# A change to a kernel

A Trainium2 kernel in Tile. Each change is traced through the code before it is run; then its result is given, and at the end why.

## The inputs

From the reference program:

~~~python
D_MODEL = 1024
BATCH = 1
SEQ = 256
DEPTH = 2
CHUNK = 64
HG_HEADS = 4
HG_DK = 128
HG_W = HG_HEADS * HG_DK
RET_HEADS = 4
RET_DK = 128
RET_DV = 256
RET_QK = RET_HEADS * RET_DK
RET_V = RET_HEADS * RET_DV
ML_HEADS = 4
ML_DK = 128
ML_DV = 256
ML_QK = ML_HEADS * ML_DK
ML_V = ML_HEADS * ML_DV
CONV_W = 4
D_FF = 4 * D_MODEL
EPS = 1e-6
GATE_CAP = 15.0
ROPE_BASE = 10000.0
N_EVEN = (DEPTH + 1) // 2
N_ODD = DEPTH // 2
EVEN_IN = 4 * HG_W + 2 * RET_QK + 2 * RET_V
EVEN_OUT = HG_W + RET_V
ODD_IN = 2 * ML_QK + 2 * ML_V + 2 * ML_HEADS
DEPTH_2 = 1
N_HEADS = 8
HEAD_DIM = 128
ATTN_WIDTH = N_HEADS * HEAD_DIM
CONV_WIDTH = 1024
CONV_K = 3
MOBA_BLOCK = 256
MOBA_TOPK = 3
Q_CHUNK = 8
N_BUCKETS = 32
MAX_DISTANCE = 128
IN_WIDTHS = (ATTN_WIDTH, ATTN_WIDTH, ATTN_WIDTH, ATTN_WIDTH,
             CONV_WIDTH, CONV_WIDTH, CONV_WIDTH, CONV_WIDTH,
             D_MODEL, D_MODEL)
IN_COLS = sum(IN_WIDTHS)
IN_OFFSETS = tuple(int(o) for o in np.cumsum(IN_WIDTHS)[:-1])
def setup_inputs(seed=0):
    out = dict(first_inputs(seed))
    for name, value in second_inputs(seed + 1).items():
        if name != "x":
            out[name + "_2"] = value
    return out
def setup_inputs(seed=0):
    import zlib
    import numpy as np
    out = dict(_drawn_inputs(seed))
    spreads = {}
    factors = {'hg_lower_bound': 2.934,
     'od_conv_b': 7.458,
     'norm_g_2': 8.0,
     'rel_bias_2': 64.0,
     'w_o_attn_2': 3.774}
    for name, (base, spread) in spreads.items():
        noise = np.random.default_rng([zlib.crc32(name.encode()), seed]).standard_normal(out[name].shape)
        drawn = base * np.exp(spread * noise) if base else spread * noise
        out[name] = __import__('jax').numpy.asarray(drawn.astype(out[name].dtype))
    for name, factor in factors.items():
        out[name] = (out[name] * factor).astype(out[name].dtype)
    return out
~~~

## The kernel

This version passes the check below. Parts that the changes do not touch are left out, as marked.

~~~python
import math
from contextlib import ExitStack
import numpy as np
import concourse.bass as bass
import concourse.tile as tile
from concourse import mybir
from concourse._compat import with_exitstack
F32 = mybir.dt.float32
F32R = mybir.dt.float32r
U32 = mybir.dt.uint32
AF = mybir.ActivationFunctionType
ALU = mybir.AluOpType
# ... lines 13 to 17 left out
NU = 8
RB = 5
# ... lines 20 to 24 left out
LAST = -1.0
# ... lines 26 to 31 left out
        self.done = False
class Sched:
# ... lines 34 to 36 left out
        self.E = {"a": 0.0, "v": 0.0, "g": 0.0, "p": 0.0}
        self.W = {}
# ... lines 39 to 67 left out
    def op(self, e, cost, writes=(), reads=()):
        st = self.E[e]
        if e != "p":
            st = max(st, self.t - 3000.0)
        for ap in reads:
            nm, lo, hi = self.span(ap)
            for l, h, t, w in self.W.get(nm, ()):
                if l < hi and lo < h:
                    st = max(st, t + self.lat(w, e))
        for ap in writes:
            nm, lo, hi = self.span(ap)
            for tab in (self.W, self.R):
                for l, h, t, w in tab.get(nm, ()):
                    if l < hi and lo < h:
                        st = max(st, t + self.lat(w, e))
# ... lines 83 to 91 left out
        self.E[e] = f
# ... lines 93 to 96 left out
    def reuse(self, tag, bufs, ap):
        ring = self.ring.setdefault(tag, [])
        ring.append(ap)
        if len(ring) > bufs:
            old = ring.pop(0).tensor.name
            acc = self.W.get(old, []) + self.R.get(old, [])
# ... lines 103 to 105 left out
        self.W[nm] = self.W.get(nm, []) + [(lo, hi, t, "d")]
    def start(self, gen):
        j = Job(gen)
        self.jobs.append(j)
        if self.cur is None:
            self.step(j)
        return j
# ... lines 113 to 131 left out
    def finish(self, j):
        while not j.emitted:
            self.t = max(self.t, min(k.wake for k in self.jobs))
            self.run()
# ... lines 136 to 158 left out
def tile_model(ctx: ExitStack, tc: tile.TileContext, I: dict, out: bass.AP, stop=None):
    nc = tc.nc
    sc = Sched()
    cpool = ctx.enter_context(tc.tile_pool(name="const", bufs=1))
    pool = ctx.enter_context(tc.tile_pool(name="work", bufs=1))
    psum = ctx.enter_context(tc.tile_pool(name="psum", bufs=4, space=bass.MemoryType.PSUM))
# ... lines 165 to 172 left out
    def s4(dt=F32, n=1024):
        return pool.tile([128, n], dt, tag="s4", bufs=10, name=nm("s4_"))
    def s2(dt=F32, n=512):
        return pool.tile([128, n], dt, tag="s2", bufs=8, name=nm("s2_"))
    def small(n=8):
        return pool.tile([128, 16], F32, tag="sm", bufs=24, name=nm("sm_"))
    def mmb():
        t = psum.tile([128, 512], F32, tag="mm", bufs=4, name=nm("mm_"))
        sc.reuse("mm", 4, t)
        return t
    def axb():
        t = psum.tile([128, 512], F32, tag="ax", bufs=4, name=nm("ax_"))
        sc.reuse("ax", 4, t)
        return t
# ... lines 187 to 193 left out
    def A(o, i, f=AF.Copy, **kw):
        c = fs(i) / 1.2 + 90
        ptr = [kw[k] for k in ("bias", "scale") if isap(kw.get(k))]
        acc = [kw["accum_out"]] if isap(kw.get("accum_out")) else []
        c += 93 * len(ptr) + 93 * len(acc)
        if f in TABLES and TABLES[f] != sc.table:
            sc.table = TABLES[f]
            c += 1283
        sc.op("a", c, [o] + acc, [i] + ptr)
        nc.scalar.activation(o, i, f, **kw)
    def tt(o, a, b, op, e="v"):
        sc.op(e, fs(o) * (1.0417 if e == "v" else 2.1) + 70, [o], [a, b])
        (nc.vector if e == "v" else nc.gpsimd).tensor_tensor(out=o, in0=a, in1=b, op=op)
    def ts(o, a, s1, s2_, op0, op1=None, e="v"):
        ptr = [k for k in (s1, s2_) if isap(k)]
        sc.op(e, fs(o) * (0.55 if e == "v" else 1.1) + 70 + 40 * len(ptr), [o], [a] + ptr)
        kw = {} if op1 is None else {"op1": op1}
        (nc.vector if e == "v" else nc.gpsimd).tensor_scalar(
            out=o, in0=a, scalar1=s1, scalar2=s2_, op0=op0, **kw)
    def stt(o, a, s, b, op0, op1, **kw):
        sc.op("v", fs(o) * 1.0417 + 70 + (60 if isap(s) else 0), [o], [a, b] + ([s] if isap(s) else []))
        nc.vector.scalar_tensor_tensor(out=o, in0=a, scalar=s, in1=b, op0=op0, op1=op1, **kw)
    def rec(o, i):
        sc.op("v", fs(i) * 6.3 + 60, [o], [i])
        nc.vector.reciprocal(o, i)
# ... lines 219 to 224 left out
    def mm(o, l, r, start, stop_, c):
        sc.op("p", c, [o], [l, r])
        nc.tensor.matmul(o, l, r, start=start, stop=stop_)
# ... lines 228 to 234 left out
    def load(o, i, q=None):
        sc.came(o, max(sc.E["p"], 0.0) + 4000.0)
        (q or nc.sync).dma_start(o, i)
    x = cpool.tile([128, 2, D], F32, name="x")
    ident = cpool.tile([128, 128], F32, name="ident")
    epst = cpool.tile([128, 1], F32, name="epst")
    ones = cpool.tile([128, 128], F32R, name="ones")
    vec_in = pool.tile([84, 128], F32, tag="s2", bufs=8, name="vec_in")
    vec = cpool.tile([128, 84], F32, name="vec")
# ... lines 244 to 247 left out
    gml = cpool.tile([128, 256], F32, name="gml")
    xr = I["x"][0].rearrange("(t p) d -> p t d", p=128)
    for h in range(2):
        load(x[:, 0, h * 512:(h + 1) * 512], xr[:, 0, h * 512:(h + 1) * 512])
    nc.vector.memset(epst, EPS)
    def gain(ap, q=None):
        t = s4()
        load(t, ap.partition_broadcast(128), q)
        return t
    ng = I["norm_g"]
    G = {("g", 0, 0): gain(ng[0, 0])}
    load(ident, I["k_ident"])
    units = []
    prog = []
    marks = {}
    def unit(ap):
        units.append(ap)
        return len(units) - 1
    def U(uid, fn, cost):
# ... lines 267 to 273 stand in the diff
    order = []
    def emit_load():
        k = st["load"]
        kind, val = order[k]
        t = pool.tile([128, 1024], F32, tag="raw", bufs=RB, name=nm("raw_"))
        src = units[val] if kind == "w" else val[0]
        if len(src.shape) == 3:
            load(t.rearrange("p (a c) -> p a c", a=src.shape[1]), src)
        else:
            load(t, src)
        raws[k] = t
        free = st["done"][k - RB] if k >= RB else 0.0
        st["dma"] = max(st["dma"], free + 2000.0) + 1480.0
        st["arrive"].append(st["dma"])
        sc.W[t.tensor.name] = [(0, 1024, st["dma"], "d")]
        st["load"] += 1
    def emit_split():
        k = st["split"]
        kind, val = order[k]
# ... lines 293 to 298 stand in the diff
            tt(u[:, 1, :], t, u[:, 0, :].bitcast(F32), ALU.subtract, "g" if fg < fv + POOL_BIAS else "v")
            tiles[val] = u
            st["live"] += 1
        else:
            val[1](t)
        st["done"].append(max(sc.E["v"], sc.E["a"] + 1300.0))
        st["split"] += 1
    def pump():
        while True:
            k = st["split"]
            if st["load"] < len(order) and st["load"] < k + RB:
                emit_load()
                continue
            if k >= len(order):
                return
            if order[k][0] == "w" and st["live"] >= NU:
                return
            if order[k][0] == "w" and due[order[k][1]] - st["at"] > LEAD:
                if st["arrive"][k] > sc.t + 300 or sc.E["a"] > sc.t + 800 or \
                        min(sc.E["v"], sc.E["g"] + 1100.0) > sc.t + 500:
                    return
            elif st["arrive"][k] > sc.t + 1500:
                return
            emit_split()
    sc.pump = pump
    def need(uid):
        while uid not in tiles:
            if st["load"] <= st["split"]:
                emit_load()
            emit_split()
    def run_prog():
        last = {}
        for i, s_ in enumerate(prog):
            if s_[0] == "u":
                last[s_[1]] = i
        at = 0.0
        for k, uid, fn, c in prog:
            if k == "u":
                due.setdefault(uid, at)
            at += c
        for i, (k, uid, fn, c) in enumerate(prog):
            if k == "f":
                fn()
            else:
                need(uid)
                fn(tiles[uid])
# ... lines 345 to 350 stand in the diff
        hi, lo = act.l(0, T, kt), act.l(1, T, kt)
        mm(ps, hi, u[:, 0, off:off + 512], start, False, 216.3)
        mm(ps, hi, u[:, 1, off:off + 512], False, False, 216.3)
        mm(ps, lo, u[:, 0, off:off + 512], False, stop_, 216.3)
    def mmB(ps, act, kt, u, off, start, stop_):
        wh, wl = u[:, 0, off:off + 128], u[:, 1, off:off + 128]
        mm(ps, wh, act.r(0, kt), start, False, 109.0)
        mm(ps, wh, act.r(1, kt), False, False, 109.0)
        mm(ps, wl, act.r(0, kt), False, stop_, 109.0)
    def units1(w, c0, k0=0, nk=8):
        return [unit(w[(k0 + 2 * j) * 128:(k0 + 2 * j + 2) * 128, c0:c0 + 512]
                     .rearrange("(a p) c -> p a c", p=128)) for j in range(nk // 2)]
    def units2(w, k0, nk):
        return [unit(w[(k0 + j) * 128:(k0 + j + 1) * 128, 0:1024]) for j in range(nk)]
    def blockA(w, c0, act, evac, alloc=None):
        us = units1(w, c0)
        ps = {}
        def fn(j):
            def g(u):
                for T in range(2):
                    if j == 0:
                        ps[T] = (alloc or mmb)()
# ... lines 373 to 377 left out
        F(lambda: evac(ps))
    def blockA_half(w, c0, act, evac):
        us = units1(w, c0)
        for T in range(2):
            ps = {}
            def fn(j, T=T, ps=ps):
                def g(u):
                    if j == 0:
                        ps[0] = mmb()
# ... lines 387 to 391 left out
            F(lambda T=T, ps=ps: evac(T, ps[0]))
    def stagA(wcs, act, evac, before=None):
        us = [units1(w, c) for w, c in wcs]
        for T in range(2):
            if before is not None:
                F(lambda T=T: before(T))
            for b in range(2):
                ps = {}
                def fn(j, T=T, b=b, ps=ps):
                    def g(u):
                        if j == 0:
                            ps[0] = mmb()
                        for a in range(2):
                            mmA(ps[0], act(), T, 2 * j + a, u, a * 512, j == 0 and a == 0, j == 3 and a == 1)
                    return g
                for j in range(4):
                    U(us[b][j], fn(j), 1300.0)
                F(lambda T=T, b=b, ps=ps: evac(T, b, ps[0]))
    def blockB(w, c0, act, evac, alloc=None, nk=8):
        us = units1(w, c0, 0, nk)
        ps = []
# ... lines 413 to 424 left out
    def junk():
        return pool.tile([128, 512], F32, tag="junk", bufs=1, name=nm("junk_"))
# ... lines 427 to 439 left out
    def to_act(src, act, T, k0, n):
        pt = axb()
        for j in range(n):
            tr(pt[:, j * 128:(j + 1) * 128], src[:, j * 128:(j + 1) * 128], ident)
        p3 = pt[:, :n * 128].rearrange("p (k c) -> p k c", k=n)
        A(act.w(0, T, k0, n), p3)
        tt(act.w(1, T, k0, n), p3, act.w(0, T, k0, n).bitcast(F32), ALU.subtract)
    def pre(T, g, act, shift=None, wait=0.0):
        if wait:
            yield wait
        s_ = Stat()
        s_.first(x[:, T, 0:512])
        rs = s_.second(x[:, T, 512:1024])
        hb, at = [], []
# ... lines 454 to 460 left out
        for h in range(2):
            yield (at[h],)
            to_act(hb[h], act, T, h * 4, 4)
        yield LAST
    def post(T, st_, yb, g):
        rs = st_.second(yb[1])
        for h in range(2):
            c = slice(h * 512, h * 512 + 512)
            t = s2()
            stt(t, yb[h], rs, g[:, c], ALU.mult, ALU.mult)
            tt(x[:, T, c], x[:, T, c], t, ALU.add, "g" if h == 0 else "v")
        yield
    def chain(T, st_, yb, gpost, gpre, act, shift=None):
        yield from post(T, st_, yb, gpost)
        if gpre is not None:
            yield from pre(T, gpre() , act(), shift() if shift else None)
    class Stage:
        def __init__(self):
            self.job = {}
            self.act = None
        def get(self):
            if self.act is None:
                self.act = new_act8()
            return self.act
        def before(self, T):
            sc.finish(self.job[T])
# ... lines 487 to 489 left out
    def out_stag(us, act_of, nxt, gpost, gpre, shift=None, ybanks=None, first=True):
        n = len(us)
        yb = ybanks if ybanks is not None else {}
        for T in range(2):
            st_ = []
            for h, j in row_order(n):
                def g(u, T=T, h=h, j=j):
                    if first and j == 0:
                        yb[T, h] = mmb()
                    act, kt = act_of(j)
                    mmA(yb[T, h], act, T, kt, u, h * 512, first and j == 0, j == n - 1)
                U(us[j], g, 650.0)
                if (h, j) == (0, n - 1):
                    def f0(T=T, st_=st_):
                        st_.append(Stat())
# ... lines 505 to 510 stand in the diff
    w_ev = I["ev_w_in"][0]
    h0 = Stage()
    E1 = {}
    def setup():
        nc.vector.memset(ones.bitcast(F32), 1.0)
        A(small()[:, 0:1], epst, AF.Sqrt)
        warm = axb()
        for _ in range(WARM):
            nc.tensor.matmul(warm.rearrange("p (a c) -> p a c", a=4), ones, bc(ones, 4), start=True, stop=True)
        sc.t = 1200.0 + WARM * 427.0
        for _ in range(2):
            emit_load()
        load(x[:, 1, :], xr[:, 1, :])
        for T in range(2):
            h0.job[T] = sc.start(pre(T, G["g", 0, 0], h0.get(), wait=3000.0 * T))
    def small_loads():
        rows = [(I["hg_lower_bound"], 12), (I["od_conv_w"][0], 32), (I["od_conv_b"], 8),
                (I["conv_w_2"][0], 24), (I["c_2"], 8)]
        o = 0
        for ap, n in rows:
            load(vec_in[o:o + n, :], ap.rearrange("a (b p) -> (a b) p", p=128), nc.gpsimd)
            o += n
        E1["masks"] = s4().rearrange("p (l c) -> p l c", l=8)
        load(E1["masks"], I["k_masks"], nc.gpsimd)
        load(ghg, I["ev_hg_norm_g"][0].partition_broadcast(128), nc.gpsimd)
        load(gret, I["ev_ret_norm_g"][0].partition_broadcast(128), nc.gpsimd)
        load(gml, I["od_ml_norm_g"][0].partition_broadcast(128), nc.gpsimd)
    F(setup)
    def vec_job():
        pt = axb()
        tr(pt[:, 0:84], vec_in, ident[0:84, 0:84])
        A(vec, pt[:, 0:84])
        e = small(16)
        m = small()
        tt(m[:, 0:4], vec[:, 0:4], vec[:, 4:8], ALU.max)
        tt(m[:, 0:4], m[:, 0:4], vec[:, 8:12], ALU.max)
        tt(e[:, 0:12].rearrange("p (a b) -> p a b", a=3), vec[:, 0:12].rearrange("p (a b) -> p a b", a=3),
           bc(m[:, 0:4], 3), ALU.subtract)
        A(e[:, 0:12], e[:, 0:12], AF.Exp)
        tt(m[:, 0:4], e[:, 0:4], e[:, 4:8], ALU.add)
        tt(m[:, 0:4], m[:, 0:4], e[:, 8:12], ALU.add)
        rec(m[:, 4:8], m[:, 0:4])
        tt(lbv[:, 0:4], e[:, 0:4], m[:, 4:8], ALU.mult)
        ts(lbv[:, 4:8], lbv[:, 0:4], -1.0, 1.0, ALU.mult, ALU.add)
# ... lines 555 to 576 left out
    def ev_f(ps):
        def job():
            KQ, QP = a8(), a8()
            E1["KQ"], E1["QP"] = KQ, QP
            sf = s4()
            nc.gpsimd.memset(QP[:, 0:1024], 0.0)
            for i in range(2):
                A(sf[:, i * 512:i * 512 + 512], ps[i], AF.Sigmoid)
            for h in range(4):
                c = slice(h * 256, h * 256 + 256)
                ts(sf[:, c], sf[:, c], lbv[:, 4 + h:5 + h], lbv[:, h:h + 1], ALU.mult, ALU.add)
            ts(KQ[:, 0:1024], sf, -1.0, 1.0, ALU.mult, ALU.add)
            yield
            A(QP[:, 1024:2048], sf, AF.Ln)
            yield LAST
        E1["fjob"] = sc.start(job())
    blockB(w_ev, 512, h0.get, ev_f)
    def ev_q(ps):
        def job():
            s_ = s4()
            for i in range(2):
                A(s_[:, i * 512:i * 512 + 512], ps[i], AF.Sigmoid)
                tt(E1["KQ"][:, 1024 + i * 512:1536 + i * 512], ps[i], s_[:, i * 512:i * 512 + 512], ALU.mult)
            yield
            yield from hgrn()
        sc.finish(E1["fjob"])
        E1["hg"] = sc.start(job())
    def hgrn():
# ... lines 605 to 607 left out
        for T in range(2):
# ... lines 609 to 616 left out
        def part(t, o):
            return lambda h, T: t[:, o + h * 256 + T * 128:o + h * 256 + T * 128 + 128]
        for T in range(2):
            masked(7, T, part(KQ, 0), part(KQ, 1024))
        yield
        for l in range(8):
            h = 1 << l
            gn = 512 // h
            E = s4()
# ... lines 626 to 647 left out
        for T in range(2):
            po = axb()
# ... lines 650 to 678 left out
    def rope_evac(key):
        def evac(ps):
            def job():
                dst = s4()
                E1[key] = dst
                for T in range(2):
                    p3 = ps[T].rearrange("p (h c) -> p h c", h=4)
                    m1, m2 = s2(), s2()
                    a3, b3 = (m.rearrange("p (h c) -> p h c", h=4) for m in (m1, m2))
                    cs, sn = (E1[k][:, T * 128:T * 128 + 128] for k in ("cos", "sin"))
                    tt(a3, p3, bc(cs, 4), ALU.mult)
                    tt(b3[:, :, 0:64], p3[:, :, 64:128], bc(sn[:, 0:64], 4), ALU.mult)
                    tt(b3[:, :, 64:128], p3[:, :, 0:64], bc(sn[:, 64:128], 4), ALU.mult)
                    tt(m1, m1, m2, ALU.add, "g")
                    yield
                    pt = axb()
                    for h in range(4):
                        tr(pt[:, h * 128:h * 128 + 128], m1[:, h * 128:h * 128 + 128], ident)
                    A(dst[:, T * 512:T * 512 + 512], pt)
                yield LAST
# ... lines 699 to 702 left out
    def ret_scores():
        def job():
            q4, k4 = (E1[k].rearrange("p (t h c) -> p t h c", t=2, h=4) for k in ("rq", "rk"))
            S0 = s4()
            S1 = s2()
            dec = E1["decay"].rearrange("p (h t) -> p h t", h=4)
            for i in range(2):
                sp = axb()
                for h in range(2):
                    mm(sp[:, h * 256:h * 256 + 256], k4[:, 0, 2 * i + h, :], q4[:, :, 2 * i + h, :], True, True, 432.0)
                tt(S0[:, i * 512:i * 512 + 512], sp, E1["decay"][:, i * 512:i * 512 + 512], ALU.mult)
            sp = axb()
            for h in range(4):
                mm(sp[:, h * 128:h * 128 + 128], k4[:, 1, h, :], q4[:, 1, h, :], True, True, 216.0)
            tt(S1.rearrange("p (h c) -> p h c", h=4), sp.rearrange("p (h c) -> p h c", h=4), dec[:, :, 0:128], ALU.mult)
            E1["S0"], E1["S1"] = S0, S1
            yield LAST
# ... lines 720 to 735 left out
    def ret_out(b):
        def job():
            S0, S1 = E1["S0"], E1["S1"]
            for T in range(2):
                po = axb()
# ... lines 741 to 762 left out
    def ret_g(b):
        def evac(ps):
            def job():
                sg = [s2(), s2()]
                for T in range(2):
                    A(sg[T], ps[T], AF.Sigmoid)
                for T in range(2):
                    tt(sg[T], ps[T], sg[T], ALU.mult)
                    tt(sg[T], sg[T], E1["o", T, b], ALU.mult)
                    yield
                    to_act(sg[T], E1["act_r"], T, 4 * b, 4)
                yield LAST
# ... lines 775 to 797 left out
    for T in range(2):
# ... lines 799 to 806 left out
    m0 = Stage()
    out_stag(us_r, lambda j: (E1["act_r"], j), m0, lambda: G["g", 0, 1], lambda: G["g", 0, 2], ybanks=yb0, first=False)
    marks["s3"] = (len(prog), m0)
    def mlp(l, stage, nxt, gpost, gpre, shift=None, ada=None):
# ... lines 811 to 816 left out
        def evac_a(T, b, ps):
            def job():
                if T == 0:
                    Z[b] = z_tile(b)
                r, s_ = s2(), s2()
                A(r, ps, AF.Relu)
                tt(s_, r, r, ALU.mult)
                yield
                pt = axb()
                for j in range(4):
                    tr(pt[:, j * 128:j * 128 + 128], s_[:, j * 128:j * 128 + 128], ident)
                p3 = pt.rearrange("p (k c) -> p k c", k=4)
                hi, lo = (Z[b].p[i][:, :, T * 128:T * 128 + 128] for i in range(2))
                A(hi, p3)
                tt(lo, p3, hi.bitcast(F32), ALU.subtract)
                yield LAST
            zj[b, T] = sc.start(job())
        def evac_b(b):
            def evac(ps):
                def job():
                    Z[b] = z_tile(b)
                    for i in range(2):
                        r, s_ = s2(), s2()
                        A(r, ps[i], AF.Relu)
                        tt(s_, r, r, ALU.mult)
                        hi, lo = (Z[b].p[k][:, 2 * i:2 * i + 2, :].rearrange("p k c -> p (k c)") for k in range(2))
                        A(hi, r, AF.Square)
                        tt(lo, s_, hi.bitcast(F32), ALU.subtract)
                    yield LAST
                zj[b, 0] = zj[b, 1] = sc.start(job())
            return evac
        yb = {}
        def w2_block(b):
            us = units2(w2, 4 * b, 4)
            F(lambda: (sc.finish(zj[b, 0]), sc.finish(zj[b, 1])))
            for j in range(4):
                def g(u, j=j):
                    for T in range(2):
                        for h in range(2):
                            if b == 0 and j == 0:
                                yb[T, h] = mmb()
                            mmA(yb[T, h], Z[b], T, j, u, h * 512, b == 0 and j == 0, False)
                U(us[j], g, 2600.0)
        stagA([(w1, 0), (w1, 512)], stage.get, evac_a, stage.before)
        for b in range(2, 8):
            blockB(w1, b * 512, stage.get, evac_b(b), axb)
            if b == 3:
                F(gains([k for k in (gpost, gpre) if k is not None]))
# ... lines 865 to 872 stand in the diff
    mlp(0, m0, o_in, ("g", 0, 3), ("g", 1, 0))
    marks["m0"] = (len(prog), o_in)
    w_od = I["od_w_in"][0]
    E2 = {}
    def od_v(T, b, ps):
        if b == 0:
            E2["v", T] = s4(n=1028)
# ... lines 880 to 891 stand in the diff
            tt(gw[:, 1, :, c], s_, gw[:, 0, :, c].bitcast(F32), ALU.subtract)
        E2["mneg"] = s2()[:, 0:256]
# ... lines 894 to 902 stand in the diff
        pg = axb()
        act = o_in.get()
        for kt in range(8):
            for i, (a, b) in enumerate(((0, 0), (1, 0), (0, 1))):
                mm(pg[0:36, 0:256], gw[:, a, kt, :], act.r(b, kt), kt == 0 and i == 0, kt == 7 and i == 2, 109.0)
        def job():
            rows = [s2() for _ in range(4)]
            ig, z, e, u, B, M, a, lf = (rows[i // 2][0:4, (i % 2) * 256:(i % 2) * 256 + 256] for i in range(8))
            A(ig, pg[0:4, 0:256], AF.Tanh, bias=gb[0:4, 1:2], scale=1.0 / 15.0)
            A(z, pg[32:36, 0:256], AF.Tanh, bias=gb[32:36, 1:2], scale=1.0 / 15.0)
            ts(ig, ig, 15.0, None, ALU.mult)
            ts(z, z, 15.0, None, ALU.mult)
            stt(e, z, -1.0, z, ALU.mult, ALU.min)
            yield
            A(e, e, AF.Exp)
            ts(u, e, 1.0, None, ALU.add)
            ts(lf, u, 1.0, None, ALU.subtract)
            tt(lf, e, lf, ALU.subtract)
            A(u, u, AF.Ln)
            tt(lf, lf, u, ALU.add)
            ts(z, z, 0.0, None, ALU.min)
            tt(lf, z, lf, ALU.subtract)
            nc.vector.memset(z, 1.0)
            sc.op("v", 700.0, [B], [lf])
            nc.vector.tensor_tensor_scan(out=B, data0=z, data1=lf, initial=0.0, op0=ALU.mult, op1=ALU.add)
            tt(a, ig, B, ALU.subtract)
            sc.op("v", 700.0, [M], [a])
            nc.vector.tensor_tensor_scan(out=M, data0=a, data1=a, initial=0.0, op0=ALU.max, op1=ALU.max)
            ts(ig, M, -1.0, None, ALU.mult)
            tt(B, ig, B, ALU.subtract)
            yield
            A(B, B, AF.Exp)
            yield
            pc = axb()
            for T in range(2):
                for i, src in enumerate((a, B)):
                    tr(pc[:, T * 8 + i * 4:T * 8 + i * 4 + 4], src[:, T * 128:T * 128 + 128], ident[0:4, 0:4], 64.0)
            col = pool.tile([128, 16], F32, tag="col", name="col")
            cp(col, pc[:, 0:16])
            E2["col"] = col
            E2["negM"] = ig
            mneg, sel = E2["mneg"], E2["sel"]
            yield
            for i in range(2):
                pm = axb()
                for k in range(2):
                    h = 2 * i + k
                    mm(pm[:, k * 256:k * 256 + 256], sel[:, h * 128:h * 128 + 128], ig, True, True, 432.0)
                W0 = s2()
                if i == 0:
                    E2["W1t"] = s2()
                W1 = E2["W1t"][:, i * 256:i * 256 + 256]
                for k in range(2):
                    h = 2 * i + k
                    stt(W0[:, k * 256:k * 256 + 256], pm[:, k * 256:k * 256 + 256], col[:, h:h + 1], mneg,
# ... lines 958 to 994 stand in the diff
                E2[key] = y
                yield LAST
            E2[key + "job"] = sc.start(job())
        return evac
    blockB(w_od, 0, o_in.get, od_qk("q", 0, 1.0))
    def od_k_evac(ps):
        od_qk("k", 4, 128.0 ** -0.5)(ps)
        E2["act"] = new_act8()
        def job():
            while not (E2["qjob"].done and E2["kjob"].done and E2["gjob"].done):
# ... lines 1005 to 1010 stand in the diff
            sp = axb()
            for kk in range(2):
                h = 2 * i + kk
                mm(sp[:, kk * 256:kk * 256 + 256], k[:, h * 256:h * 256 + 128], q[:, h * 256:h * 256 + 256],
                   True, True, 432.0)
            tt(E2["W0", i], sp, E2["W0", i], ALU.mult)
            sp = axb()
            for kk in range(2):
                h = 2 * i + kk
                mm(sp[:, kk * 128:kk * 128 + 128], k[:, h * 256 + 128:h * 256 + 256],
                   q[:, h * 256 + 128:h * 256 + 256], True, True, 216.0)
            tt(E2["W1", i], sp[:, 0:256], E2["W1", i], ALU.mult)
# ... lines 1023 to 1033 stand in the diff
                mm(p_[:, 0:257], E2["W0", i][:, kk * 256:kk * 256 + 128], vv[0], True, True, 434.0)
# ... lines 1035 to 1069 stand in the diff
    def od_act(j):
        return E2["act"], j
    def od_out():
# ... lines 1073 to 1079 stand in the diff
                        yb[T, h] = mmb()
                    mmA(yb[T, h], E2["act"], T, j, u, h * 512, j == 0, j == 7)
                U(us_o[j], g, 650.0)
                if (h, j) == (0, 7):
                    def f0(T=T, st_=st_):
                        st_.append(Stat())
                        st_[0].first(yb[T, 0])
                    F(f0)
            def f1(T=T, st_=st_):
# ... lines 1089 to 1094 stand in the diff
    ada_units = [(k, c) for k in range(8) for c in range(3)]
    def ada_use(k, c):
# ... lines 1097 to 1131 stand in the diff
    w_in = I["w_in_2"][0]
    E3 = {}
    stop3 = len(prog)
    marks["m1"] = (len(prog), y_in)
    def l3_v(T, b, ps):
        if b == 0:
            E3["v", T] = s4()
        A(E3["v", T][:, b * 512:b * 512 + 512], ps)
    def bias_load():
        E3["oh"] = oh = s2()[:, 0:384]
        E3["rb"] = rb = small()[:, 0:8]
        E3["bm"] = bm = s2()[:, 0:384]
        load(oh[0:32, :], I["k_onehot"], nc.gpsimd)
        load(rb[0:32, :], I["rel_bias_2"], nc.gpsimd)
        load(bm[0:8, :], I["k_bmask"], nc.gpsimd)
    F(bias_load)
    stagA([(w_in, 2048), (w_in, 2560)], y_in.get, l3_v, y_in.before)
    def bias_job():
        oh, rb, bm = E3["oh"], E3["rb"], E3["bm"]
        pb = axb()
        mm(pb[0:8, 0:384], rb[0:32, 0:8], oh[0:32, :], True, True, 640.0)
        tt(bm[0:8, :], pb[0:8, 0:384], bm[0:8, :], ALU.add)
        scr = dram.tile([8, 128, 384], F32, name="scr")
        load(scr, bm[0:8, None, :].to_broadcast([8, 128, 384]))
        E3["bias"] = a8().rearrange("p (h c) -> p h c", h=8)
        load(E3["bias"], bass.AP(tensor=scr.tensor, offset=scr.offset + 127,
                                 ap=[[383, 128], [128 * 384, 8], [1, 256]]))
        yield LAST
    def silu_fm(ps, dst):
        for i in range(2):
            c = slice(i * 512, i * 512 + 512)
            A(dst[:, c], ps[i], AF.Sigmoid)
            tt(dst[:, c], ps[i], dst[:, c], ALU.mult)
    def l3_g(b):
        def evac(ps):
            E3["g", b] = s4()
# ... lines 1168 to 1171 left out
    for b in range(2):
        blockB(w_in, 3072 + 512 * b, y_in.get, l3_g(b))
# ... lines 1174 to 1186 left out
    def attn(b, prev, ps):
# ... lines 1188 to 1194 left out
        po = None
        for hh in range(4):
# ... lines 1197 to 1221 left out
            if hh % 2 == 0:
                po = axb()
# ... lines 1224 to 1236 left out
    def conv_half(b):
# ... lines 1238 to 1242 left out
        def cx(ps):
            def job():
# ... lines 1245 to 1267 left out
        def cg(ps):
            def job():
                g = s4()
                t_ = a8(F32R)
                act = Act(t_[:, 0:1024], t_[:, 1024:2048], "kt", 4)
                E3["cT", b] = act
                silu_fm(ps, g)
                for i in range(2):
                    c = slice(i * 512, i * 512 + 512)
                    tt(g[:, c], g[:, c], K["y"][:, c], ALU.mult)
                    k0 = 2 * i
                    hi, lo = (act.p[n][:, k0:k0 + 2, :].rearrange("p k c -> p (k c)") for n in range(2))
                    A(hi, g[:, c])
                    tt(lo, g[:, c], hi.bitcast(F32), ALU.subtract)
                yield LAST
# ... lines 1283 to 1301 left out
    def wo_conv(b):
        def evac(ps):
            def job():
                if b == 0:
                    E3["mT"] = Act(a8(F32R), a8(F32R), "kt", 8)
                ma, mc = E3["ma", b], E3["mc", b]
                for i in range(2):
                    c = slice(i * 512, i * 512 + 512)
                    tt(mc[:, c], ps[i], mc[:, c], ALU.mult)
                    tt(ma[:, c], ma[:, c], mc[:, c], ALU.add)
                    k0 = 4 * b + 2 * i
                    hi, lo = (E3["mT"].p[n][:, k0:k0 + 2, :].rearrange("p k c -> p (k c)") for n in range(2))
                    A(hi, ma[:, c])
                    tt(lo, ma[:, c], hi.bitcast(F32), ALU.subtract)
                yield LAST
# ... lines 1317 to 1333 left out
    def fin(T):
# ... lines 1335 to 1338 left out
        for h in range(2):
            c = slice(h * 512, h * 512 + 512)
            t = s2()
            tt(t, yf[T, h], gate[:, c], ALU.mult)
            tt(x[:, T, c], x[:, T, c], t, ALU.add)
# ... lines 1344 to 1347 left out
        for h in range(2):
            c = slice(h * 512, h * 512 + 512)
            t = s2()
            stt(t, x[:, T, c], rs, gf[:, c], ALU.mult, ALU.mult)
            load(outr[:, T, c], t)
        yield LAST
    F(lambda: sc.finish(E3["mj", 0]))
    for T in range(2):
        for part_ in range(2):
            if T == 0 and part_ == 1:
                F(lambda: sc.finish(E3["mj", 1]))
            for h, j in [o_ for o_ in row_order(8) if o_[1] // 4 == part_]:
                def g2_(u, T=T, h=h, j=j):
                    if j == 0:
                        yf[T, h] = mmb()
                    mmA(yf[T, h], E3["mT"], T, j, u, h * 512, j == 0, j == 7)
                U(us_f[j], g2_, 650.0)
        def ff(T=T):
            fj[T] = sc.start(fin(T))
        F(ff)
    F(lambda: [sc.finish(fj[T]) for T in range(2)])
    if stop is not None:
        cut, stg = marks[stop]
        del prog[cut:]
        def dump():
            for T in range(2):
                sc.finish(stg.job[T])
                load(outr[:, T, :], x[:, T, :])
        F(dump)
    first = []
    for s_ in prog:
        if s_[0] == "u" and s_[1] not in first:
            first.append(s_[1])
    slots = {}
    if "mlp1" in marks and stop in (None, "m1"):
        lo_, hi_ = marks["mlp1"][0], marks["m1"][0]
# ... lines 1384 to 1397 stand in the diff
        order.append(("w", uid))
        for k, c in slots.get(uid, []):
            order.append(("ada", (w_ada[k * 128:k * 128 + 128, c * 1024:c * 1024 + 1024], ada_use(k, c))))
    run_prog()
_INS = ["x", "norm_g", "hg_lower_bound", "ev_w_in", "ev_hg_norm_g", "ev_ret_norm_g", "ev_w_out", "od_w_in",
        "od_conv_w", "od_conv_b", "od_gate_b", "od_ml_norm_g", "od_w_out", "mlp_w1", "mlp_w2", "c_2", "norm_g_2",
        "w_ada_2", "b_ada_2", "w_in_2", "conv_w_2", "w_o_attn_2", "w_o_conv_2", "w_out_2", "rel_bias_2", "final_g_2"]
_OUTS = [((1, 256, 1024), "float32")]
def _constants():
    f4 = np.float32
    half = 64
    inv = (f4(10000.0) ** (-np.arange(half, dtype=f4) / f4(half))).astype(f4)
    ang = (np.arange(S, dtype=f4)[:, None] * inv[None, :]).astype(f4)
    cos, sin = np.cos(ang).astype(f4), np.sin(ang).astype(f4)
    i = np.arange(128)
    s_, t_ = i[:, None], i[None, :]
# ... lines 1414 to 1464 left out
~~~

## The check

Each version is built for the chip and then run in the instruction-level simulator with its race detector on. The run must end, and the outputs must be finite and agree with the reference within bounds. A version can fail by a data race, a semaphore race, a deadlock, NaN or inf, wrong values, a read of memory that it has not written, or a refusal by the build. The simulator fills memory that was never written with NaN and refuses most reads of bytes that still belong to an earlier tile. Tile gives a tile its slot at its first write; tiles of one tag take their slots in the order in which the code first writes them, while other ready work may be reordered; a deadlock over slots is found when the kernel is built.

## Change 1, to the kernel above

~~~diff
--- before.py
+++ after.py
@@ -267,7 +267,7 @@
         prog.append(("u", uid, fn, cost))
     def F(fn):
         prog.append(("f", None, fn, 0.0))
-    st = dict(at=0.0, load=0, split=0, live=0, arrive=[], done=[], dma=6000.0)
+    st = dict(at=0.0, load=0, split=0, live=0, nu=0, free=[], arrive=[], done=[], dma=6000.0)
     raws = {}
     due = {}
     tiles = {}
@@ -293,6 +293,9 @@
         t = raws.pop(k)
         if kind == "w":
             u = pool.tile([128, 2, 1024], F32R, tag="u", bufs=NU, name=nm("u_"))
+            if len(st["free"]) >= st["nu"] - NU + 1 > 0:
+                sc.W[u.tensor.name] = [(0, 2048, st["free"][st["nu"] - NU], "p")]
+            st["nu"] += 1
             A(u[:, 0, :], t)
             hi_t = sc.E["a"] + sc.OTHER
             fv, fg = max(sc.E["v"], hi_t) + 1137.0, max(sc.E["g"], hi_t) + 2220.0
@@ -345,6 +348,7 @@
                 if last[uid] == i:
                     del tiles[uid]
                     st["live"] -= 1
+                    st["free"].append(sc.t)
                 st["at"] += c
             pump()
     def mmA(ps, act, T, kt, u, off, start, stop_):
@@ -505,6 +509,8 @@
                         st_[0].first(yb[T, 0])
                     F(f0)
             def f1(T=T, st_=st_):
+                if shift is not None:
+                    sc.finish(MOD["job"])
                 nxt.job[T] = sc.start(chain(T, st_[0], (yb[T, 0], yb[T, 1]), gpost(),
                                             gpre, nxt.get, shift))
             F(f1)
@@ -865,8 +871,6 @@
             w2_block(b - 2)
         us = units2(w2, 24, 8)
         F(lambda: [sc.finish(zj[b, T]) for b in (6, 7) for T in range(2)])
-        if ada is not None:
-            F(lambda: sc.finish(MOD["job"]))
         out_stag(us, lambda j: (Z[6 + j // 4], j % 4), nxt, lambda: G[gpost],
                  (lambda: G[gpre]) if gpre is not None else ada, ybanks=yb, first=False, shift=shift)
     o_in = Stage()
@@ -880,12 +884,16 @@
             nc.gpsimd.memset(E2["v", T].rearrange("p (h c) -> p h c", h=4)[:, :, 256:257], 1.0)
         A(E2["v", T].rearrange("p (h c) -> p h c", h=4)[:, 2 * b:2 * b + 2, 0:256],
           ps.rearrange("p (h c) -> p h c", h=2))
+    def od_gate_load():
+        E2["rw"] = s2()[:, 0:64].rearrange("p (k c) -> p k c", k=8)
+        load(E2["rw"], w_od[:, 3072:3080].rearrange("(k p) c -> p k c", p=128))
+        E2["gb"] = gb = pool.tile([36, 2], F32, tag="gb", name="gb")
+        for i in range(2):
+            load(gb[32 * i:32 * i + 4, 0:1], I["od_gate_b"][0, i].rearrange("(h o) -> h o", o=1))
     def od_gate_w():
-        raw_w = s2()[:, 0:64]
         E2["gw"] = gw = pool.tile([128, 2, 8, 36], F32R, tag="gw", name="gw")
         nc.vector.memset(gw.bitcast(F32), 0.0)
-        r3 = raw_w.rearrange("p (k c) -> p k c", k=8)
-        load(r3, w_od[:, 3072:3080].rearrange("(k p) c -> p k c", p=128))
+        r3, gb = E2["rw"], E2["gb"]
         for i in range(2):
             c, s_ = slice(32 * i, 32 * i + 4), r3[:, :, 4 * i:4 * i + 4]
             A(gw[:, 0, :, c], s_)
@@ -894,9 +902,7 @@
         load(E2["mneg"], I["k_mneg"], nc.gpsimd)
         E2["sel"] = s2()[0:4, :]
         load(E2["sel"], I["k_sel"], nc.gpsimd)
-        E2["gb"] = gb = pool.tile([36, 2], F32, tag="gb", name="gb")
         for i in range(2):
-            load(gb[32 * i:32 * i + 4, 0:1], I["od_gate_b"][0, i].rearrange("(h o) -> h o", o=1))
             ts(gb[32 * i:32 * i + 4, 1:2], gb[32 * i:32 * i + 4, 0:1], 1.0 / 15.0, None, ALU.mult)
     def od_gates():
         gw, gb = E2["gw"], E2["gb"]
@@ -958,37 +964,48 @@
                         ALU.add, ALU.min)
                     stt(W1[:, k * 128:k * 128 + 128], pm[:, k * 256 + 128:k * 256 + 256], col[:, 8 + h:9 + h],
                         mneg[:, 0:128], ALU.add, ALU.min)
-                A(W0, W0, AF.Exp)
-                A(W1, W1, AF.Exp)
                 E2["W0", i], E2["W1", i] = W0, W1
-                yield
+            yield
+            for i in range(2):
+                A(E2["W0", i], E2["W0", i], AF.Exp)
+            A(E2["W1t"], E2["W1t"], AF.Exp)
+            yield LAST
         E2["gjob"] = sc.start(job())
     def od_og(T, b, ps):
-        if b == 0:
-            E2["sg", T] = s4()
-        A(E2["sg", T][:, b * 512:b * 512 + 512], ps, AF.Sigmoid)
+        def job():
+            sg = s2()
+            A(sg, ps, AF.Sigmoid)
+            while not E2["og", T].done:
+                yield 100.0
+            y = E2["y", T][:, b * 512:b * 512 + 512]
+            tt(y, y, sg, ALU.mult)
+            yield
+            to_act(y, E2["act"], T, 4 * b, 4)
+            yield LAST
+        E2["oj", T, b] = sc.start(job())
+    prog.insert(marks["m0"][0] - 20, ("f", None, od_gate_load, 0.0))
     F(od_gate_w)
-    stagA([(w_od, 2048), (w_od, 2560)], o_in.get, od_og, o_in.before)
+    stagA([(w_od, 1024), (w_od, 1536)], o_in.get, od_v, o_in.before)
     F(od_gates)
     def od_qk(key, o, scale):
         def evac(ps):
             def job():
                 y, s_ = s4(), s4()
-                xs = s4()
-                for i in range(2):
-                    A(xs[:, i * 512:i * 512 + 512], ps[i])
+                def part(c):
+                    return ps[c // 2][:, (c % 2) * 256:(c % 2) * 256 + 256]
                 for c in range(4):
                     kc = o + c
-                    p_ = ps[c // 2][:, (c % 2) * 256:(c % 2) * 256 + 256]
-                    A(y[:, c * 256:c * 256 + 256], p_, AF.Identity, scale=vec[:, 12 + 24 + kc:13 + 24 + kc],
+                    A(y[:, c * 256:c * 256 + 256], part(c), AF.Identity, scale=vec[:, 12 + 24 + kc:13 + 24 + kc],
                       bias=vec[:, 44 + kc:45 + kc])
-                for c in range(4):
-                    kc = o + c
-                    for j in range(3):
-                        d = 3 - j
+                for j in range(3):
+                    d = 3 - j
+                    for c in range(4):
+                        kc = o + c
                         yv = y[:, c * 256 + d:c * 256 + 256]
-                        stt(yv, xs[:, c * 256:c * 256 + 256 - d], vec[:, 12 + 8 * j + kc:13 + 8 * j + kc], yv,
+                        stt(yv, part(c)[:, 0:256 - d], vec[:, 12 + 8 * j + kc:13 + 8 * j + kc], yv,
                             ALU.mult, ALU.add)
+                    if j < 2:
+                        yield (sc.E["v"] - 600.0,)
                 yield
                 A(s_, y, AF.Sigmoid)
                 stt(y, y, scale, s_, ALU.mult, ALU.mult)
@@ -1005,6 +1022,8 @@
                 yield 300.0
             yield from mix()
         E2["mix"] = sc.start(job())
+        for T in range(2):
+            E2["og", T] = sc.start(mix_out(T))
     def mix():
         q, k = E2["q"], E2["k"]
         for i in range(2):
@@ -1023,11 +1042,13 @@
             yield
     def mix_out(T):
         yield
+        while not (E2["mix"].done if T == 0 else E2["og", 0].done):
+            yield 200.0
         col = E2["col"]
         po = []
         for h in range(4):
             i, kk = h // 2, h % 2
-            p_ = axb()
+            p_ = axb() if h < 2 else mmb()
             po.append(p_)
             vv = [E2["v", t][:, h * 257:h * 257 + 257] for t in range(T + 1)]
             if T == 0:
@@ -1035,35 +1056,26 @@
             else:
                 mm(p_[:, 0:257], E2["W0", i][:, kk * 256 + 128:kk * 256 + 256], vv[0], True, False, 434.0)
                 mm(p_[:, 0:257], E2["W1", i][:, kk * 128:kk * 128 + 128], vv[1], False, True, 434.0)
-        s_ = small()
-        for i in range(2):
-            for h in (2 * i, 2 * i + 1):
-                ts(s_[:, h:h + 1], po[h][:, 256:257], -1.0, col[:, T * 8 + 4 + h:T * 8 + 5 + h], ALU.mult, ALU.max)
-                tt(s_[:, h:h + 1], po[h][:, 256:257], s_[:, h:h + 1], ALU.max)
-            c = slice(2 * i, 2 * i + 2)
-            r_ = small()
-            rec(r_[:, c], s_[:, c])
-            for h in (2 * i, 2 * i + 1):
-                A(junk()[:, 0:256], po[h][:, 0:256], AF.Square, scale=r_[:, h:h + 1], accum_out=s_[:, 4 + h:5 + h])
-            A(s_[:, 8 + 2 * i:10 + 2 * i], s_[:, 4 + 2 * i:6 + 2 * i], AF.Sqrt, bias=epst, scale=1.0 / 256)
-            rec(r_[:, 4 + 2 * i:6 + 2 * i], s_[:, 8 + 2 * i:10 + 2 * i])
-            tt(r_[:, 4 + 2 * i:6 + 2 * i], r_[:, 4 + 2 * i:6 + 2 * i], r_[:, c], ALU.mult)
-            y = s2()
-            for h in (2 * i, 2 * i + 1):
-                yc = slice((h % 2) * 256, (h % 2) * 256 + 256)
-                stt(y[:, yc], po[h][:, 0:256], r_[:, 4 + h:5 + h], gml, ALU.mult, ALU.mult)
-            tt(y, y, E2["sg", T][:, i * 512:i * 512 + 512], ALU.mult)
-            yield
-            to_act(y, E2["act"], T, 4 * i, 4)
+        s_, r_ = small(), small()
+        for h in range(4):
+            A(junk()[:, 0:256], po[h][:, 0:256], AF.Square, accum_out=s_[:, 4 + h:5 + h])
+        for h in range(4):
+            ts(s_[:, h:h + 1], po[h][:, 256:257], -1.0, col[:, T * 8 + 4 + h:T * 8 + 5 + h], ALU.mult, ALU.max)
+        for h in range(4):
+            tt(s_[:, h:h + 1], po[h][:, 256:257], s_[:, h:h + 1], ALU.max)
+        rec(r_[:, 0:4], s_[:, 0:4])
+        tt(r_[:, 4:8], r_[:, 0:4], r_[:, 0:4], ALU.mult)
+        tt(r_[:, 4:8], r_[:, 4:8], s_[:, 4:8], ALU.mult)
+        yield (sc.E["v"] - 300.0,)
+        A(s_[:, 8:12], r_[:, 4:8], AF.Sqrt, bias=epst, scale=1.0 / 256)
+        rec(r_[:, 8:12], s_[:, 8:12])
+        tt(r_[:, 8:12], r_[:, 8:12], r_[:, 0:4], ALU.mult)
+        E2["y", T] = y = s4()
+        for h in range(4):
+            stt(y[:, h * 256:h * 256 + 256], po[h][:, 0:256], r_[:, 8 + h:9 + h], gml, ALU.mult, ALU.mult)
         yield LAST
     blockB(w_od, 512, o_in.get, od_k_evac)
-    def od_v2(T, b, ps):
-        od_v(T, b, ps)
-        if b == 1:
-            if T == 0:
-                sc.finish(E2["mix"])
-            E2["og", T] = sc.start(mix_out(T))
-    stagA([(w_od, 1024), (w_od, 1536)], o_in.get, od_v2)
+    stagA([(w_od, 2048), (w_od, 2560)], o_in.get, od_og)
     F(gains([("g", 1, 1), ("g", 1, 2)]))
     m1 = Stage()
     us_o = units2(I["od_w_out"][0], 0, 8)
@@ -1073,7 +1085,7 @@
         yb = {}
         for T in range(2):
             st_ = []
-            F(lambda T=T: sc.finish(E2["og", T]))
+            F(lambda T=T: [sc.finish(E2["oj", T, b]) for b in range(2)])
             for h, j in row_order(8):
                 def g(u, T=T, h=h, j=j):
                     if j == 0:
@@ -1089,6 +1101,7 @@
                 m1.job[T] = sc.start(chain(T, st_[0], (yb[T, 0], yb[T, 1]), G["g", 1, 1],
                                            lambda: G["g", 1, 2], m1.get))
             F(f1)
+    F(lambda: sc.finish(E2["og", 1]))
     od_out()
     marks["s8"] = (len(prog), m1)
     MOD = {}
@@ -1097,35 +1110,46 @@
         def f(t):
             if "acc" not in MOD:
                 MOD["acc"] = [s4() for _ in range(3)]
-                MOD["g2"] = gain(I["norm_g_2"][0], nc.gpsimd)
-                for i in range(3):
-                    MOD["b", i] = gain(I["b_ada_2"][0, i * 1024:i * 1024 + 1024], nc.gpsimd)
             acc = MOD["acc"][c]
             if k == 0:
                 ts(acc, t, silc[:, 0:1], None, ALU.mult)
             else:
                 stt(acc, t, silc[:, k:k + 1], acc, ALU.mult, ALU.add)
+            if k == 6:
+                MOD["b", c] = s4()[0:1, :]
+                load(MOD["b", c], I["b_ada_2"][0:1, c * 1024:c * 1024 + 1024])
+                if c == 0:
+                    MOD["g2"] = gain(I["norm_g_2"][0], nc.gpsimd)
+            if k == 7:
+                tt(acc[0:1, :], acc[0:1, :], MOD["b", c], ALU.add)
         return f
     def mod_job():
         acc = MOD["acc"]
         g2 = MOD["g2"]
-        for c in range(3):
-            dst = MOD["b", c]
-            for h in range(2):
-                src = acc[c][:, h * 512:h * 512 + 512]
-                cs = slice(h * 512, h * 512 + 512)
-                hl = s4(F32R)
-                A(hl[:, 0:512], src)
-                tt(hl[:, 512:1024], src, hl[:, 0:512].bitcast(F32), ALU.subtract)
-                yield 1500.0
-                pm = axb()
-                mm(pm, ones, hl[:, 0:512], True, False, 216.3)
-                mm(pm, ones, hl[:, 512:1024], False, True, 216.3)
-                tt(dst[:, cs], pm, dst[:, cs], ALU.add)
-                if c == 1:
-                    stt(dst[:, cs], dst[:, cs], 1.0, g2[:, cs], ALU.add, ALU.mult)
+        parts = [(c, slice(h * 512, h * 512 + 512)) for c in range(3) for h in range(2)]
+        hl = {}
+        def split(n):
+            c, cs = parts[n]
+            hl[n] = t = s4(F32R)
+            A(t[:, 0:512], acc[c][:, cs])
+            tt(t[:, 512:1024], acc[c][:, cs], t[:, 0:512].bitcast(F32), ALU.subtract)
+        split(0)
+        for n, (c, cs) in enumerate(parts):
+            yield
+            if n + 1 < len(parts):
+                split(n + 1)
+                yield 1300.0
+            t = hl.pop(n)
+            if n % 2 == 0:
+                dst = s4()
+            pm = axb()
+            mm(pm, ones, t[:, 0:512], True, False, 216.3)
+            mm(pm, ones, t[:, 512:1024], False, True, 216.3)
+            if c == 1:
+                stt(dst[:, cs], pm, 1.0, g2[:, cs], ALU.add, ALU.mult)
+            else:
+                A(dst[:, cs], pm)
             MOD[("shift", "scale", "gate")[c]] = dst
-            yield
     y_in = Stage()
     marks["mlp1"] = (len(prog), None)
     mlp(1, m1, y_in, ("g", 1, 3), None, ada=lambda: MOD["scale"], shift=lambda: MOD["shift"])
@@ -1384,14 +1408,14 @@
         us_m = [s_[1] for s_ in prog[lo_:hi_] if s_[0] == "u"]
         us_m = sorted(set(us_m), key=us_m.index)
         for n, kc in enumerate(ada_units):
-            slots.setdefault(us_m[4 + 2 * n], []).append(kc)
+            slots.setdefault(us_m[2 + 2 * n], []).append(kc)
         def mod_start():
             while any(k == "ada" for k, _ in order[st["split"]:]):
                 if st["load"] <= st["split"]:
                     emit_load()
                 emit_split()
             MOD["job"] = sc.start(mod_job())
-        k_mod = next(i for i, s_ in enumerate(prog) if s_[0] == "u" and s_[1] == us_m[-12])
+        k_mod = next(i for i, s_ in enumerate(prog) if s_[0] == "u" and s_[1] == us_m[-14])
         prog.insert(k_mod, ("f", None, mod_start, 0.0))
     w_ada = I["w_ada_2"][0]
     for uid in first:
~~~

### Trace

1. Hunks in order.
   - `st` gains `nu` and `free`.
   - `emit_split` may preset `sc.W` for a new `u` tile, and `run_prog` appends `sc.t`. Both touch only the cost model.
   - `out_stag.f1` finishes `MOD["job"]` when `shift` is given, and `mlp` loses its own finish.
   - `od_gate_load` takes one `s2` and the `gb` tile early; `od_gate_w` reads them.
   - The gates job does the three `Exp` calls on the W0 tiles and `W1t` at the end.
   - `od_og` becomes a job with one `s2` and a gated multiply.
   - The v and og `stagA` calls swap places.
   - `od_qk` drops `xs` and reads PSUM.
   - `mix_out` starts from `od_k_evac`, takes two `ax` and two `mm` banks, and writes `E2["y", T]` in `s4`.
   - `od_out` waits on `oj`; a new `F` finishes `og,1`.
   - `ada_use` adds the bias in row 0, and `mod_job` is pipelined.
   - Slots start at `us_m[2]`, and `k_mod` is `us_m[-14]`.

2. Can the index into `free` fail? The test is `len(st["free"]) >= st["nu"] - NU + 1 > 0`. At nu=7, 7-8+1=0 and it is skipped. At nu=8 it needs one entry and reads `free[0]`. At nu=20 it needs 13 and reads `free[12]`. The tuple has the four fields that `for l, h, t, w` unpacks. Engine "p" is one of the keys of `self.E`. No instruction changes.

3. Where does `od_gate_load` land? `mlp(0,...)` ends with `out_stag` over 8 units: per T 16 U entries plus f0 and f1, so 18, and 36 in all. Index -20 is the last U of T=0, and the F goes before it. `E2` is filled only when the F runs. `od_gate_w` runs after the whole of `mlp`, so `rw` and `gb` rows 0..3 and 32..35 are DMA-written before they are read. The `ts` reads only `gb[32*i:32*i+4, 0:1]`, which are exactly the rows loaded. `marks["s3"]` lies earlier, and the marks set after the insert use the new `len(prog)`; `marks["m0"]`, set before it, is then one too small, which matters only with `stop="m0"`. Closed.

4. Does `rw` starve tag `s2` (8 slots)? It holds one slot across two chains, whose `t` is transient; the body of `pre` is left out. `mneg` and `sel` then take two, and the gates job four rows, for 6. W0(0) and W1t make 8. W0(1) would be the ninth, but row 1 (`e`, `u`) has its last reader before `pc`, and rows 2 and 3 end with the transposes of `a` and `B`. Those readers are all emitted earlier, so slots come back. This closes by lifetime.

5. Gates job. `W1t` is 512 wide; i=0 and i=1 with k=0,1 write columns 0..127, 128..255, 256..383 and 384..511. The single `A(E2["W1t"], E2["W1t"], AF.Exp)` therefore meets no unwritten byte. `E2["W1", i]` is multiplied in `mix`, which runs only after `E2["gjob"].done`. Closed.

6. `od_v` now runs first. `E2["v", T]` gets its memset at b=0 and its copies at b=0,1, before any `mix_out` read. It waits on `o_in.before`, passed with this `stagA`. The og `stagA` comes after both blockB calls and needs no `before`, since both T acts are already complete.

7. `od_qk` on PSUM. `part(c)` for c=3 is `ps[1][:, 256:512]`. At j=0, d=3, the read is columns 0..252 and the output y columns 3..255, both 253 wide. The tap order per c is unchanged. Each `stt` has one PSUM tensor (`part`), an SBUF `yv` and an SBUF pointer `vec`; the Trainium skill's PSUM page allows one PSUM tensor input per VectorE instruction. Legal. Output and in1 are the same AP, so no shifted overlap arises.

8. Do the longer-held banks lock tag `mm` (4)? q holds 2 across two yields, and block k takes 2 at its first unit, making 4. The next `mmb` is in the og `stagA`, after k's four units: 8 kt × 4 × 3 × 109 = 10.5 µs of PE. q's twelve `stt` cost about 12 × (267+130) = 4.8 µs, and their yields pass `sc.E["v"] - 600`. q's last PSUM read is therefore emitted before that `mmb` of the og `stagA`. A heavy vector backlog in the model could narrow that, but the margin is about twofold. Lines 113 to 131, which step the jobs, are left out, so this rests on the modelled times.

9. `mix_out` banks. h=0,1 take `ax` and h=2,3 take `mm`. `og,0` waits for `mix.done`, which waits for `kjob.done`, so the k and q banks are released. During og T=0 or 1 the accumulating bank of `stagA` is a third `mm`, and its sigmoid is emitted at once when evac starts the job. At most three live, plus a fourth being evacuated. `og,1` waits for `og,0`, so the sets never add. `F(lambda: sc.finish(E2["og", 1]))` precedes `od_out`, so `yb` cannot take a slot whose reader is still to be emitted. An `ax` for `to_act` finds two others free. Closed.

10. Could the waits among jobs cycle? `oj` waits on `og,T`, `og,1` on `og,0`, `og,0` on `mix`, and `mix` on q, k and gates. No link points back to `oj`. `E2["og", T]` is set in `od_k_evac` before the first `od_og`. The first `yield` of `mix_out` precedes its look-up of `E2["og", 0]`.

11. `s2` with four `sg`: W0(0), W0(1), W1t and four `sg` are 7 of 8. `mneg` and `sel` die in the gates job, which was started two blockB calls earlier, over 20 µs of PE. Were the job still unemitted, the sum would be 9; the modelled times keep them apart. `s4`: v0, v1, q, k, y0, y1 and two gains are 8 of 10.

12. Values in `mix_out`. Before, the square used `scale=r`; now sum(o²) is multiplied by r². Same algebra. Range: M ≥ ig−B, so −M−B ≤ 15. Also M+B ≤ 15, so the denominator is at least e^-15 and r² at most e^30, about 1e13. No overflow. `s_` columns 0..3, 4..7 and 8..11, and `r_` 0..11, are each written before being read. `E2["y", T]` is 4×256 wide, and `od_og` takes halves 0..511 and 512..1023 into kt 0..3 and 4..7, matching `to_act(..., 4 * b, 4)`.

13. Bias in row 0. The ones matmul sums 128 partitions, so a row added once appears once in every output row. For c=1 the result is (pm+1)·g2, as before. At k=6 each c loads `MOD["b", c]`, and at k=7 it is added before `mod_job` splits. `ada_units` is k-major, so all three loads precede all three adds. `g2` is loaded at k=6, c=0. Live `s4` peaks at acc 3 + b 3 + g2 + ("g",1,3) = 8 of 10.

14. `mod_job` slots. With split(0) and split(1) emitted, acc0 has had its last read. Then acc1, acc2, g2, gain, two `hl` and dst0 make 7. At n=2 split(3) frees acc1: acc2, g2, gain, two `hl`, dst0, dst1 are 7. At n=4 split(5) frees acc2: g2, gain, two `hl` and three dst are 7. The two halves of dst are written at even and odd n with their own `cs`, so both are filled.

15. `mod_start`. `mlp(1)` has 8+24+24+8 = 64 units. Slots 2+2n for n=23 end at 48; us_m[-14] is 50. All ada entries stand before unit 50. It falls inside blockB(7), whose two `ax` banks are open; `pm` uses another bank and is read straight after. `MOD["job"]` exists before f1, and `sc.finish(MOD["job"])` comes before the chain evaluates `gpre()` and `shift()`. Here the removed finish is replaced.

16. Forecast. No fault is certain. The riskiest new accesses are the conv reads held in q's PSUM banks, drained within block k by `yield (sc.E["v"] - 600.0,)`, and the `mm` banks of `mix_out`, covered by `F(lambda: sc.finish(E2["og", 1]))`. What remains is a slot deadlock if the unseen job stepping differs from the modelled times. A pass is expected.

Verdict before the run: it passes the check (chance of passing: 80 in 100).

### Result

The version passed the check.

## Why change 1 passed

A near version deadlocked:

~~~text
DeadlockException: Deadlock detected!
Tile raw_645_4211 (needed by I-4212, InstDMACopy from kernel.py::237) is waiting for a slot of tag 'raw' of pool 'work' (bufs=5); all of that tag's slots are held by raw_591_3947, raw_597_3969, raw_599_3980, raw_603_3999, raw_605_4010.
Tile ax_630_4090 (needed by I-4091, InstMatmult from kernel.py::230) is waiting for a slot of tag 'ax' of pool 'psum' (bufs=4); all of that tag's slots are held by ax_620_4057, ax_621_4060, ax_622_4063, ax_623_4066.
If the tiles on a line above must be live at the same time, raise bufs= for their tag or give some of them another tag.
  line 1485, in kernel: with _tile.TileContext(nc) as tc:
~~~

From that version to this one (the hunks that bear on the fault; 2 others are left out):

~~~diff
--- before.py
+++ after.py
@@ -1050,5 +1049,5 @@
         for h in range(4):
             i, kk = h // 2, h % 2
-            p_ = axb()
+            p_ = axb() if h < 2 else mmb()
             po.append(p_)
             vv = [E2["v", t][:, h * 257:h * 257 + 257] for t in range(T + 1)]
@@ -1103,4 +1102,5 @@
                                            lambda: G["g", 1, 2], m1.get))
             F(f1)
+    F(lambda: sc.finish(E2["og", 1]))
     od_out()
     marks["s8"] = (len(prog), m1)
~~~

The weak place is the set of four banks that `mix_out` keeps across `yield (sc.E["v"] - 300.0,)`. Their last readers, the `stt` calls on `po[h]`, are emitted only after that yield. `p_ = axb() if h < 2 else mmb()` keeps two of tag `ax`'s four slots free for another job's transposes.

The near version had `p_ = axb()` for every head. Its message shows `ax_620` to `ax_623` holding the whole tag and `ax_630` refused. The six names between fit the `s_`, `r_` and four `junk()` tiles that precede the yield, so the next `ax` request came inside it, before `y = s4()`.

Likely the holder was `mix_out(1)`, and the request a `to_act` transpose of `od_og` for T = 0. That transpose was emitted ahead of the `stt` calls that free the banks, and the build found the cycle. The rule comes from the message: `bufs=4`, all slots held. The `raw` line shows a second tag waiting, likely a consequence.

Using `mmb` brings `mm` under pressure. `F(lambda: sc.finish(E2["og", 1]))` emits the last readers before `od_out` takes its `yb` banks. Whether the version fails without that line is not run; nor were the other two differences isolated.

On a chip. No chip run of this version is shown, and a pass in the simulator leaves that open.

The trace in hindsight. Step 9 decided it: two `ax` and two `mm` banks, "finds two others free" for `to_act`, and the finish before `od_out`. It did not describe the four-`ax` cycle, but it closed that place.

Step 14 is false at n=4: "g2, gain, two `hl` and three dst are 7". `g2` is last read at n=3, so the live count is 6.

Step 11 is false in "the sum would be 9": while `sel` still has a reader, so does the row holding `ig`, so that count gives 10.

Step 2 is false in "No instruction changes": the preset `sc.W` entry moves the modelled times, and those choose the engine of the subtract in `emit_split` (`"g" if fg < fv + POOL_BIAS else "v"`) and steer when `pump` emits.

Steps 8, 9 and 11 rested on modelled times and the left-out job stepping. The pass settles that this build found slots for `mm`, `ax` and `s2`; it does not confirm the time margins.

To carry over. When a job holds PSUM tiles across a yield and their readers come after it, count the tag's slots against what other jobs may request during that yield. If some are moved to another tag, check that their readers are emitted before that tag's next large user.
